# Filler matmuls on the tensor engine around the last routing steps, before the expert phase

A Trainium2 kernel in raw Bass, reviewed for correctness before it was run.

## The reference

~~~python
import jax, jax.numpy as jnp
from jax import lax
import numpy as np
D_MODEL = 1024
BATCH = 1
SEQ = 128
DEPTH = 1
DEC_BATCH = 1
DEC_SEQ = 512
PAST_LEN = 128
GRID_W = 64
MIX_W = D_MODEL
LRU_W = MIX_W // 2
LRU_BLOCKS = 8
LRU_BS = LRU_W // LRU_BLOCKS
LRU_CONV = 4
LRU_PAD_L = 2
LRU_PAD_R = 1
RGLRU_C = 8.0
GLA_W = MIX_W - LRU_W
GLA_HEADS = 4
GLA_DV = GLA_W // GLA_HEADS
GLA_DK = GLA_DV // 2
GLA_QK = GLA_HEADS * GLA_DK
GLA_RANK = 16
GLA_TAU = 16.0
GLA_CHUNK = 64
N_GROUPS = 4
EXP_PER_GROUP = 4
N_EXPERTS = N_GROUPS * EXP_PER_GROUP
TOP_K_IN_GROUP = 2
D_EXPERT = 256
EPS = 1e-6
IN_SIZES = (LRU_W, LRU_W, GLA_QK, GLA_QK, GLA_W, GLA_W, 2 * GLA_RANK)
IN_SPLITS = tuple(int(s) for s in np.cumsum(IN_SIZES)[:-1])
IN_COLS = int(sum(IN_SIZES))
kernel_name = "hybrid_lru_gla_hmoe_diffusion_step"
def rmsnorm(x, g):
    x32 = x.astype(jnp.float32)
    y = x32 * lax.rsqrt(jnp.mean(x32 * x32, axis=-1, keepdims=True) + EPS)
    return (y * g.astype(jnp.float32)).astype(x.dtype)
def centred_conv(x, w, b):
    L = x.shape[-2]
    pad = [(0, 0)] * (x.ndim - 2) + [(LRU_PAD_L, LRU_PAD_R), (0, 0)]
    xp = jnp.pad(x, pad)
    y = b.astype(x.dtype)
    for j in range(LRU_CONV):
        y = y + xp[..., j:j + L, :] * w[j].astype(x.dtype)
    return y
def rglru_scan(x, logit_r, logit_i, lam, h0, reverse):
    log_a = RGLRU_C * jax.nn.sigmoid(logit_r) * jax.nn.log_sigmoid(lam.astype(jnp.float32))
    a = jnp.exp(log_a)
    bterm = jnp.sqrt(-jnp.expm1(2.0 * log_a)) * jax.nn.sigmoid(logit_i) * x
    idx = -1 if reverse else 0
    bterm = bterm.at[:, idx].add(a[:, idx] * h0)
    def comb(e1, e2):
        a1, b1 = e1
        a2, b2 = e2
        return a1 * a2, a2 * b1 + b2
    _, h = lax.associative_scan(comb, (a, bterm), reverse=reverse, axis=1)
    h_fin = h[:, 0] if reverse else h[:, -1]
    return h, h_fin
def gla_scan(q, k, v, logg, s0):
    B, H, T, _ = q.shape
    N = T // GLA_CHUNK
    rs = lambda t: t.reshape(B, H, N, GLA_CHUNK, t.shape[-1])
    q, k, v, logg = rs(q), rs(k), rs(v), rs(logg)
    b = jnp.cumsum(logg, axis=3)
    b_ref = b[:, :, :, GLA_CHUNK // 2 - 1:GLA_CHUNK // 2, :]
    b_last = b[:, :, :, -1:, :]
    att = jnp.einsum('bhnid,bhnjd->bhnij', q * jnp.exp(b - b_ref), k * jnp.exp(b_ref - b))
    mask = jnp.tril(jnp.ones((GLA_CHUNK, GLA_CHUNK), dtype=bool))
    att = jnp.where(mask, att, 0.0)
    o_intra = jnp.einsum('bhnij,bhnjv->bhniv', att, v)
    q_in = q * jnp.exp(b)
    kv = jnp.einsum('bhnjd,bhnjv->bhndv', k * jnp.exp(b_last - b), v)
    decay = jnp.exp(b_last[:, :, :, 0, :])
    def step(s, inp):
        q_c, kv_c, d_c = inp
        o = jnp.einsum('bhid,bhdv->bhiv', q_c, s)
        return d_c[..., None] * s + kv_c, o
    s_fin, o_inter = lax.scan(step, s0, (jnp.moveaxis(q_in, 2, 0), jnp.moveaxis(kv, 2, 0),
                                         jnp.moveaxis(decay, 2, 0)))
    o = o_intra + jnp.moveaxis(o_inter, 0, 2)
    return o.reshape(B, H, T, v.shape[-1]), s_fin
def mixer(h, on_grid, s_lru, s_gla, w_in, conv_w, conv_b, lru_wr, lru_br, lru_wi, lru_bi, lru_lam,
          gla_wg, gla_bg, gla_norm_g, w_out):
    B, T, _ = h.shape
    dt = h.dtype
    f32 = jnp.float32
    z = jnp.einsum('btd,de->bte', h, w_in)
    xl, yl, q, k, v, og, gdn = jnp.split(z, IN_SPLITS, axis=-1)
    if on_grid:
        rows = T // GRID_W
        xc = centred_conv(xl.reshape(B, rows, GRID_W, LRU_W), conv_w, conv_b).reshape(B, T, LRU_W)
    else:
        xc = centred_conv(xl, conv_w, conv_b)
    xc = xc.astype(f32)
    xb = xc.reshape(B, T, LRU_BLOCKS, LRU_BS)
    lr = jnp.einsum('btnc,sncd->sbtnd', xb, lru_wr.astype(f32)).reshape(2, B, T, LRU_W) \
        + lru_br.astype(f32)[:, None, None, :]
    li = jnp.einsum('btnc,sncd->sbtnd', xb, lru_wi.astype(f32)).reshape(2, B, T, LRU_W) \
        + lru_bi.astype(f32)[:, None, None, :]
    s_lru = s_lru.astype(f32)
    h_f, sf_f = rglru_scan(xc, lr[0], li[0], lru_lam[0], s_lru[:, 0], False)
    h_b, sf_b = rglru_scan(xc, lr[1], li[1], lru_lam[1], s_lru[:, 1], True)
    lru_out = jax.nn.gelu(yl) * (h_f + h_b).astype(dt)
    new_lru = jnp.stack([sf_f, sf_b], axis=1)
    heads = lambda t, d: t.reshape(B, T, GLA_HEADS, d).transpose(0, 2, 1, 3).astype(f32)
    qh = heads(q, GLA_DK) * (GLA_DK ** -0.5)
    kh = heads(k, GLA_DK)
    vh = heads(v, GLA_DV)
    glog = jnp.einsum('btsr,srk->sbtk', gdn.reshape(B, T, 2, GLA_RANK).astype(f32), gla_wg.astype(f32)) \
        + gla_bg.astype(f32)[:, None, None, :]
    glog = jax.nn.log_sigmoid(glog) / GLA_TAU
    g_f = heads(glog[0], GLA_DK)
    g_b = heads(glog[1], GLA_DK)
    s_gla = s_gla.astype(f32)
    o_f, S_f = gla_scan(qh, kh, vh, g_f, s_gla[:, 0])
    fl = lambda t: jnp.flip(t, axis=2)
    o_b, S_b = gla_scan(fl(qh), fl(kh), fl(vh), fl(g_b), s_gla[:, 1])
    o = o_f + fl(o_b)
    o = o * lax.rsqrt(jnp.mean(o * o, axis=-1, keepdims=True) + EPS) * gla_norm_g.astype(f32)
    o = o.transpose(0, 2, 1, 3).reshape(B, T, GLA_W).astype(dt) * jax.nn.silu(og)
    new_gla = jnp.stack([S_f, S_b], axis=1)
    out = jnp.einsum('bte,ed->btd', jnp.concatenate([lru_out, o], axis=-1), w_out)
    return out, new_lru, new_gla
def hier_moe(h, router_gw, router_gb, router_ew, router_eb, exp_w13, exp_w2):
    B, T, D = h.shape
    dt = h.dtype
    xt = h.reshape(B * T, D)
    lg = (xt @ router_gw + router_gb).astype(jnp.float32)
    pg = jax.nn.softmax(lg, axis=-1)
    gsel = jnp.argmax(lg, axis=-1)
    pg_sel = jnp.take_along_axis(pg, gsel[:, None], axis=1)[:, 0]
    le = (xt @ router_ew + router_eb).astype(jnp.float32).reshape(B * T, N_GROUPS, EXP_PER_GROUP)
    le_sel = jnp.take_along_axis(le, gsel[:, None, None], axis=1)[:, 0]
    pe = jax.nn.softmax(le_sel, axis=-1)
    topv, topi = lax.top_k(pe, TOP_K_IN_GROUP)
    topv = topv / jnp.sum(topv, axis=-1, keepdims=True)
    w_grp = jnp.sum(jax.nn.one_hot(topi, EXP_PER_GROUP, dtype=jnp.float32) * topv[..., None], axis=1)
    gate = (jax.nn.one_hot(gsel, N_GROUPS, dtype=jnp.float32)[:, :, None]
            * (pg_sel[:, None] * w_grp)[:, None, :]).reshape(B * T, N_EXPERTS).astype(dt)
    hid = jnp.einsum('nd,edf->nef', xt, exp_w13)
    a, bgl = jnp.split(hid, 2, axis=-1)
    act = jax.nn.silu(a) * bgl * gate[:, :, None]
    out = jnp.einsum('nef,efd->nd', act, exp_w2)
    return out.reshape(B, T, D)
def block(x, mod, on_grid, s_lru, s_gla, norm1_g, w_in, conv_w, conv_b, lru_wr, lru_br, lru_wi, lru_bi,
          lru_lam, gla_wg, gla_bg, gla_norm_g, w_out, norm2_g, router_gw, router_gb, router_ew, router_eb,
          exp_w13, exp_w2):
    shift1, scale1, gate1, shift2, scale2, gate2 = jnp.split(mod.astype(x.dtype), 6, axis=-1)
    h = rmsnorm(x, norm1_g) * (1.0 + scale1) + shift1
    mix, new_lru, new_gla = mixer(h, on_grid, s_lru, s_gla, w_in, conv_w, conv_b, lru_wr, lru_br, lru_wi,
                                  lru_bi, lru_lam, gla_wg, gla_bg, gla_norm_g, w_out)
    x = x + gate1 * mix
    h = rmsnorm(x, norm2_g) * (1.0 + scale2) + shift2
    x = x + gate2 * hier_moe(h, router_gw, router_gb, router_ew, router_eb, exp_w13, exp_w2)
    return x, new_lru, new_gla
def setup_inputs(seed: int = 0) -> dict:
    key = jax.random.key(seed)
    ks = jax.random.split(key, 32)
    nrm = lambda k, shape, s: jax.random.normal(k, shape, jnp.float32) * s
    a0 = jax.random.uniform(ks[16], (DEPTH, 2, LRU_W), jnp.float32, 0.9, 0.999)
    s = a0 ** (1.0 / RGLRU_C)
    lam = jnp.log(s) - jnp.log1p(-s)
    return {
        "x_prompt": nrm(ks[0], (BATCH, SEQ, D_MODEL), 1.0),
        "x_sample": nrm(ks[1], (DEC_BATCH, DEC_SEQ, D_MODEL), 1.0),
        "state_lru": nrm(ks[2], (DEC_BATCH, DEPTH, 2, LRU_W), 0.5),
        "state_gla": nrm(ks[3], (DEC_BATCH, DEPTH, 2, GLA_HEADS, GLA_DK, GLA_DV), 0.3),
        "c": nrm(ks[4], (DEC_BATCH, D_MODEL), 1.0),
        "c_ctx": nrm(ks[5], (D_MODEL,), 1.0),
        "ada_w": nrm(ks[6], (DEPTH, D_MODEL, 6 * D_MODEL), 0.5 * D_MODEL ** -0.5),
        "ada_b": nrm(ks[7], (DEPTH, 6 * D_MODEL), 0.02),
        "norm1_g": 1.0 + nrm(ks[8], (DEPTH, D_MODEL), 0.02),
        "w_in": nrm(ks[9], (DEPTH, D_MODEL, IN_COLS), D_MODEL ** -0.5),
        "conv_w": nrm(ks[10], (DEPTH, LRU_CONV, LRU_W), LRU_CONV ** -0.5),
        "conv_b": nrm(ks[11], (DEPTH, LRU_W), 0.02),
        "lru_wr": nrm(ks[12], (DEPTH, 2, LRU_BLOCKS, LRU_BS, LRU_BS), LRU_BS ** -0.5),
        "lru_br": nrm(ks[13], (DEPTH, 2, LRU_W), 0.02),
        "lru_wi": nrm(ks[14], (DEPTH, 2, LRU_BLOCKS, LRU_BS, LRU_BS), LRU_BS ** -0.5),
        "lru_bi": nrm(ks[15], (DEPTH, 2, LRU_W), 0.02),
        "lru_lam": lam,
        "gla_wg": nrm(ks[17], (DEPTH, 2, GLA_RANK, GLA_QK), GLA_RANK ** -0.5),
        "gla_bg": nrm(ks[18], (DEPTH, 2, GLA_QK), 0.02),
        "gla_norm_g": 1.0 + nrm(ks[19], (DEPTH, GLA_DV), 0.02),
        "w_out": nrm(ks[20], (DEPTH, MIX_W, D_MODEL), MIX_W ** -0.5),
        "norm2_g": 1.0 + nrm(ks[21], (DEPTH, D_MODEL), 0.02),
        "router_gw": nrm(ks[22], (DEPTH, D_MODEL, N_GROUPS), D_MODEL ** -0.5),
        "router_gb": nrm(ks[23], (DEPTH, N_GROUPS), 0.01),
        "router_ew": nrm(ks[24], (DEPTH, D_MODEL, N_EXPERTS), D_MODEL ** -0.5),
        "router_eb": nrm(ks[25], (DEPTH, N_EXPERTS), 0.01),
        "exp_w13": nrm(ks[26], (DEPTH, N_EXPERTS, D_MODEL, 2 * D_EXPERT), D_MODEL ** -0.5),
        "exp_w2": nrm(ks[27], (DEPTH, N_EXPERTS, D_EXPERT, D_MODEL), D_EXPERT ** -0.5),
        "final_g": 1.0 + nrm(ks[28], (D_MODEL,), 0.02),
    }
def reference(x_prompt, x_sample, state_lru, state_gla, c, c_ctx, ada_w, ada_b, norm1_g, w_in, conv_w,
              conv_b, lru_wr, lru_br, lru_wi, lru_bi, lru_lam, gla_wg, gla_bg, gla_norm_g, w_out, norm2_g,
              router_gw, router_gb, router_ew, router_eb, exp_w13, exp_w2, final_g):
    yp = x_prompt
    ys = x_sample
    Bp = x_prompt.shape[0]
    new_lru = []
    new_gla = []
    for l in range(DEPTH):
        lp = dict(norm1_g=norm1_g[l], w_in=w_in[l], conv_w=conv_w[l], conv_b=conv_b[l], lru_wr=lru_wr[l],
                  lru_br=lru_br[l], lru_wi=lru_wi[l], lru_bi=lru_bi[l], lru_lam=lru_lam[l], gla_wg=gla_wg[l],
                  gla_bg=gla_bg[l], gla_norm_g=gla_norm_g[l], w_out=w_out[l], norm2_g=norm2_g[l],
                  router_gw=router_gw[l], router_gb=router_gb[l], router_ew=router_ew[l],
                  router_eb=router_eb[l], exp_w13=exp_w13[l], exp_w2=exp_w2[l])
        mod_ctx = (jax.nn.silu(c_ctx) @ ada_w[l] + ada_b[l])[None, None, :]
        mod_lat = (jax.nn.silu(c) @ ada_w[l] + ada_b[l])[:, None, :]
        z_lru = jnp.zeros((Bp, 2, LRU_W), jnp.float32)
        z_gla = jnp.zeros((Bp, 2, GLA_HEADS, GLA_DK, GLA_DV), jnp.float32)
        yp, s_l, s_g = block(yp, mod_ctx, False, z_lru, z_gla, **lp)
        new_lru.append(s_l)
        new_gla.append(s_g)
        ys, _, _ = block(ys, mod_lat, True, state_lru[:, l], state_gla[:, l], **lp)
    y_prompt = rmsnorm(yp, final_g)
    y_sample = rmsnorm(ys, final_g)
    state_lru_new = jnp.stack(new_lru, axis=1)
    state_gla_new = jnp.stack(new_gla, axis=1)
    return (y_prompt, y_sample, state_lru_new, state_gla_new)
_drawn_inputs = setup_inputs
def setup_inputs(seed=0):
    import zlib
    import numpy as np
    out = dict(_drawn_inputs(seed))
    spreads = {}
    factors = {'state_gla': 8.0,
     'lru_br': 8.0,
     'lru_bi': 7.092,
     'gla_bg': 6.551,
     'gla_norm_g': 8.0,
     'norm2_g': 5.157,
     'router_gb': 8.0,
     'router_eb': 8.0,
     'final_g': 2.748}
    for name, (base, spread) in spreads.items():
        noise = np.random.default_rng([zlib.crc32(name.encode()), seed]).standard_normal(out[name].shape)
        drawn = base * np.exp(spread * noise) if base else spread * noise
        out[name] = __import__('jax').numpy.asarray(drawn.astype(out[name].dtype))
    for name, factor in factors.items():
        out[name] = (out[name] * factor).astype(out[name].dtype)
    return out
~~~

## The kernel before

This version passed the check below.

Parts that the change does not touch are left out, as marked.

~~~python
from contextlib import ExitStack
import concourse.bass as bass
from concourse import mybir
F32 = mybir.dt.float32
I32 = mybir.dt.int32
U32 = mybir.dt.uint32
ALU = mybir.AluOpType
ACT = mybir.ActivationFunctionType
AX = mybir.AxisListType
P = 128
EPS = 1e-6
GRID_W = 64
CHUNK = 64
RGLRU_C = 8.0
GLA_TAU = 16.0
def hybrid_step(nc, x_prompt, x_sample, state_lru, state_gla, c, c_ctx, ada_w, ada_b, norm1_g, w_in,
                conv_w, conv_b, lru_wr, lru_br, lru_wi, lru_bi, lru_lam, gla_wg, gla_bg, gla_norm_g,
                w_out, norm2_g, router_gw, router_gb, router_ew, router_eb, exp_w13, exp_w2, final_g,
                y_prompt, y_sample, state_lru_new, state_gla_new):
    D = x_sample.shape[2]
    NS = x_sample.shape[1]
    NP = x_prompt.shape[1]
    N = NS + NP
    KD = D // P
    NT = N // P
    ST = NS // P
    LW = lru_br.shape[2]
    LC = LW // P
    LB = lru_wr.shape[3]
    HEADS, DK, DV = state_gla.shape[3:]
    QK = HEADS * DK
    QT = QK // P
    RANK = gla_wg.shape[2]
    NC = N // CHUNK
    SC = NS // CHUNK
    NG = router_gw.shape[2]
    NE = router_ew.shape[2]
    EG = NE // NG
    DE = exp_w2.shape[2]
    DC = DE // P
    CAP = P - 32
    NOV = 2 * N // (CAP + 1)
    NU = NE + NOV
    NW = EG
    PAD = GRID_W + 3
    PADS = NS // GRID_W * PAD
    XLP = PADS + NP + 3
# ... lines 48 to 50 left out
    rows_d = nc.dram_tensor("mod_rows", [8 * D], F32).ap()
    h2_d = nc.dram_tensor("h2_rows", [N, D], F32).ap()
    xacc_d = nc.dram_tensor("residual_rows", [N, D], F32).ap()
    ctx = ExitStack()
    with ctx:
        def sb(name, shape, dt=F32):
            return ctx.enter_context(nc.sbuf_tensor(name, shape, dt))
        def sem(name):
            return ctx.enter_context(nc.semaphore(name))
        W_WORDS = KD * 512
# ... lines 61 to 67 left out
        TMPW = 12 * N + LC * XLP + LC * N + XLP + 16 * P
# ... lines 69 to 92 left out
        NST = 8
        S = tmp[:, o0:o0 + 4 * NST * DV].rearrange("p (g c v) -> p g c v", g=4, c=NST)
# ... lines 95 to 126 left out
        NB = len(block_cols)
# ... lines 128 to 134 left out
        NSM = 89
# ... lines 136 to 144 left out
        rows_t = sb("rows_t", [8 * KD, P])
        sg0 = sb("sg0", [P, 4, DV])
        sfin = sb("sfin", [P, 4, DV])
        adrow = [s[:, :, :].rearrange("p g v -> p (g v)") for s in (sg0, sfin)]
        eps = sb("eps", [P, 1])
        zero = sb("zero", [P, P])
        ident = sb("ident", [P, P])
        ones = sb("ones", [P, P])
        before = sb("before", [P, P])
# ... lines 154 to 203 left out
        FIN, FAR = 1024, 4096
# ... lines 205 to 223 left out
        ps = ctx.enter_context(nc.psum_tensor("ps", [P, 3, 1024], F32))
        ms = ctx.enter_context(nc.psum_tensor("ms", [P, 2, 512], F32))
# ... lines 226 to 265 left out
        RING = 3
# ... lines 267 to 400 left out
        SMALL = 16 * len(sm_parts)
        BIASES = 16 * 12
# ... lines 403 to 424 left out
        def _(sp):
# ... lines 426 to 473 left out
            for s in range(2):
                for t in range(QT):
                    sp.dma_start(sg0[:, 2 * t + s, :], state_gla[0, 0, s, 2 * t:2 * t + 2].rearrange("h k v -> (h k) v")) \
                        .then_inc(sg_in, 16)
            load_piece("wo0")
# ... lines 479 to 560 left out
        def _(pool):
# ... lines 562 to 567 left out
            nc.gpsimd.memset(gd[:, 0:KD * 32], 0.0).then_inc(cs_zero, 1)
            link(nc.gpsimd.memset(ident[:, :], 0.0))
            nc.gpsimd.affine_select(out=ident[:, :], in_=ident[:, :], compare_op=ALU.not_equal, fill=1.0, base=0,
                                    pattern=[[-1, P]], channel_multiplier=1).then_inc(consts, 1)
            nc.gpsimd.memset(eps[:, :], EPS)
# ... lines 573 to 587 left out
            link(nc.gpsimd.memset(mask[CHUNK:P, 1, 0:CHUNK], 0.0))
            nc.gpsimd.iota(numbers[:, :], pattern=[[1, P]], base=0, channel_multiplier=0, allow_small_or_imprecise_dtypes=True)
            nc.gpsimd.iota(thresholds[:, :], pattern=[[P, NT]], base=0, channel_multiplier=0, allow_small_or_imprecise_dtypes=True)
            nc.gpsimd.memset(slot_tok[:, :], 0)
            nc.gpsimd.iota(tokid[:, :], pattern=[[P, NT]], base=-N, channel_multiplier=1, allow_small_or_imprecise_dtypes=True) \
                .then_inc(consts, 1)
            wait_taken(pool, "g3")
# ... lines 595 to 692 left out
        def _(act):
            A = nc.scalar.activation
# ... lines 695 to 961 left out
        def _(pe):
            mm = nc.tensor.matmul
            def start(name):
                if name in turned_keys:
# ... lines 966 to 976 left out
            def wide(dst, lhsT, rhs, first, last):
                for d, r in zip(halves(dst), halves(rhs)):
                    i = mm(d, lhsT, r, start=first, stop=last)
                return i
            pe.wait_ge(consts, 1)
            pe.wait_ge(small_in, SMALL + 16)
            nc.tensor.transpose(ms[:, 0, 0:NSM], sm_in[0:NSM, :], ident[0:NSM, 0:NSM])
            nc.tensor.transpose(ms[:, 0, P:P + 6 * KD], adab_in, ident[0:6 * KD, 0:6 * KD]).then_inc(smt_ready, 1)
            def modulation(j):
                dst = start(f"ad{j}")
# ... lines 987 to 992 left out
                for k in range(KD):
                    r = 32 * (k % 4)
                    i = mm(dst[r:r + 32, 0:512], vec[:, k, :], w[:, k, :], start=(k < 4), stop=(k >= 4), skip_group_check=True)
                i.then_inc(product_ready, 1)
            def turn_modulation(j):
                dst = start(f"aT{j}")
                wait_taken(pe, f"ad{j}")
                for m in range(4):
                    i = nc.tensor.transpose(dst[:, m * P:(m + 1) * P], adrow[modulations.index(j) % 2][:, m * P:(m + 1) * P], ident[:, :])
                i.then_inc(product_ready, 1)
            def two_of(f, j):
# ... lines 1004 to 1006 left out
            def turn_input(k, dst, ts):
                for t in ts:
                    pe.wait_ge(xhat_ready, t + 1)
                    i = nc.tensor.transpose(dst[:, t * P:(t + 1) * P], xhat[:, t, k * P:(k + 1) * P], ident[:, :])
                if ts[-1] == NT - 1:
                    i.then_inc(product_ready, 1)
# ... lines 1013 to 1030 left out
            def gates(ch, s):
                pe.wait_ge(conv_ready, ch + 1)
                for w in range(2):
                    wide(start(f"lr{ch}{s}{w}"), lruw[:, w, s, ch, :], xc[:, ch, :], True, True).then_inc(product_ready, 1)
            def values(t):
                dst = start(f"v{t}")
                w = weights("v")
                for k in range(KD):
                    i = mm(dst[:, 0:512], hT[:, k, t * P:(t + 1) * P], w[:, k, :], start=(k == 0), stop=(k == KD - 1))
                i.then_inc(product_ready, 1)
            def project_xl(t, ks):
# ... lines 1042 to 1064 left out
            project_xl(1, range(6, KD))
            project_xl(2, range(4, KD))
            pe.wait_ge(lruw_in, 16 * 8)
            gates(0, 0)
            gates(0, 1)
            project("xl3", weights("xl"), 3 * P)
            gates(1, 0)
            gates(1, 1)
            two_of(modulation, 4)
            pe.wait_ge(gdw_in, 16)
            pe.wait_ge(hT_ready, 2)
            dst = start("gd")
            for k in range(KD):
                r = 32 * (k % 4)
                for d, x in zip(halves(dst), halves(hT[:, k, :])):
                    i = mm(d[r:r + 2 * RANK, :], wgd[:, k, :], x, start=(k < 4), stop=(k >= 4), skip_group_check=True)
            i.then_inc(product_ready, 1)
            wait_tile(pe, "qk", QT)
            project("k0", weights("qk"), QK)
            pe.wait_ge(bias_in, BIASES)
            wait_taken(pe, "gd")
            for g in range(4):
                col = (g % 2) * QK + (g // 2) * P
                wide(start(f"g{g}"), wgb[:, col:col + P], gd[:, :], True, True).then_inc(product_ready, 1)
            two_of(turn_modulation, 4)
            wait_tile(pe, "qk", QT + 1)
            project("k1", weights("qk"), QK + P)
            for ch in (2, 3):
                gates(ch, 0)
                gates(ch, 1)
            wait_tile(pe, "qk", 0)
            project("q0", weights("qk"), 0)
            wait_tile(pe, "qk", 1)
            project("q1", weights("qk"), P)
            two_of(modulation, 6)
            for i in range(4):
                wait_tile(pe, "v", i)
            values(0)
            two_of(turn_modulation, 6)
            values(1)
            two_of(modulation, 8)
            values(2)
            two_of(turn_modulation, 8)
            values(3)
            two_of(modulation, 10)
            values(4)
            two_of(turn_modulation, 10)
            for g in range(4):
                r = 3 * (g % 2)
                tt = g // 2
                pe.wait_ge(kd_ready, g + 1)
                dst = start(f"kT{g}")
                for t in range(NT):
                    i = nc.tensor.transpose(dst[:, t * P:(t + 1) * P], gt[:, r + 2, t * P:(t + 1) * P], ident[:, :])
                i.then_inc(product_ready, 1)
                pe.wait_ge(qk_ready, g + 1)
                dsts = [start(f"at{g}{hh}") for hh in range(2)]
                for t in range(NT):
                    cols = slice(t * P, (t + 1) * P)
                    for hh in range(2):
                        rows_h = slice(hh * DK, (hh + 1) * DK)
                        i = mm(dsts[hh][:, cols], gt[rows_h, r + 1, cols], gt[rows_h, r, cols], start=True, stop=True)
                        if t == NT - 1:
                            i.then_inc(product_ready, 1)
                wait_tile(pe, "og", g)
                project(f"og{g}", weights("og"), g * P, range(0, KD // 2))
                wait_taken(pe, f"kT{g}")
                if g == 3:
                    pe.wait_ge(mod_out, 3)
                    nc.tensor.transpose(ms[0:8 * KD, 0, 0:P], A2[:, :, :].rearrange("p a k -> p (a k)"), ident[:, :]).then_inc(rowsT, 1)
                    pe.wait_ge(lfin_ready, 8)
                    nc.tensor.transpose(ms[0:8, 0, P:2 * P], lfin[:, :], ident[:, :]).then_inc(lfinT, 1)
                for name, chunks in ((f"kvA{g}", range(SC)), (f"kvB{g}", range(SC, NC))):
                    dst = start(name)
                    for cn in chunks:
                        half = slice((cn % 2) * CHUNK, (cn % 2 + 1) * CHUNK)
                        col = (cn % 2) * 512 + (cn - chunks[0]) // 2 * DV
                        t = cn // 2
                        for hh in range(2):
                            h = 2 * tt + hh
                            i = mm(dst[hh * DK:(hh + 1) * DK, col:col + DV],
                                   kdT[g % 2][half, t * P + hh * DK:t * P + (hh + 1) * DK], v[half, t, h * DV:(h + 1) * DV],
                                   start=True, stop=True)
                    i.then_inc(product_ready, 1)
                project(f"og{g}", weights("og"), g * P, range(KD // 2, KD))
            wait_tile(pe, "yl", 0)
            project("yl0", weights("yl"), 0)
            pe.wait_ge(sg_in, 16 * 4)
            wait_taken(pe, "kvB3")
            pe.wait_ge(qin_ready, 4)
            pe.wait_ge(att_ready, HEADS)
            def attend(t):
                dst = start(f"o{t}")
                cols = slice(t * P, (t + 1) * P)
                for tt in range(HEADS // 2):
                    outs_of = [slice(hh * 512 + tt * DV, hh * 512 + (tt + 1) * DV) for hh in range(2)]
                    for hh in range(2):
                        mm(dst[:, outs_of[hh]], att[:, 2 * tt + hh, cols], v[:, t, (2 * tt + hh) * DV:(2 * tt + hh + 1) * DV],
                           start=True, stop=False, skip_group_check=True)
                    parts = [(s, cn) for s in range(2) for cn in (2 * t, 2 * t + 1)
                             if not (cn >= SC and cn == (SC if s == 0 else NC - 1))]
                    for n, (s, cn) in enumerate(parts):
                        first = cn == (0 if s == 0 else SC - 1)
                        c = (cn % 2) * CHUNK
                        for hh in range(2):
                            rows_h = slice(hh * DK, (hh + 1) * DK)
                            state = sg0[rows_h, 2 * tt + s, :] if first else S[rows_h, 2 * tt + s, state_slot(s, cn), :]
                            i = mm(dst[c:c + CHUNK, outs_of[hh]], qin[rows_h, 2 * tt + s, cn * CHUNK:(cn + 1) * CHUNK], state,
                                   start=False, stop=(n == len(parts) - 1), skip_group_check=True)
                i.then_inc(product_ready, 1)
            def turn_o(t):
                dst = start(f"oT{t}")
                wait_taken(pe, f"o{t}")
                for h in range(HEADS):
                    i = nc.tensor.transpose(dst[:, h * P:(h + 1) * P], otok[:, t % 2, h * DV:(h + 1) * DV], ident[:, :])
                i.then_inc(product_ready, 1)
            for t in range(4):
                if t:
                    wait_tile(pe, "yl", t)
                    project(f"yl{t}", weights("yl"), t * P)
                attend(t)
                if t:
                    turn_o(t - 1)
            attend(4)
            turn_o(3)
            def turn_rows(t, half):
                pe.wait_ge(x1_half, 2 * t + half + 1)
                dst = start(f"hh{t}")
                for k in range(4 * half, 4 * half + 4):
                    i = nc.tensor.transpose(dst[:, k * P:(k + 1) * P], xres[:, t, k * P:(k + 1) * P], ident[:, :])
                i.then_inc(product_ready if half else turned_half, 1)
            def router(t, half):
                if half:
                    wait_taken(pe, f"hh{t}")
                else:
                    pe.wait_ge(rows_half, t + 1)
                for k in range(4 * half, 4 * half + 4):
                    i = mm(ms[:, 0, t * (NG + NE):(t + 1) * (NG + NE)], h2T[:, t % 2, k, :], rwA[:, 0 if t < ST else 1, k, :],
                           start=(k == 0), stop=(k == KD - 1), skip_group_check=True)
                if half:
                    i.then_inc(logits_ready, 1)
            def rank(t):
                pe.wait_ge(choice, t + 1)
                dst = ms[:, 1, 128 + t * NE:128 + (t + 1) * NE]
                i = mm(dst, before[:, :], r16[:, 2, t, :], start=True, stop=(t == 0), skip_group_check=True)
                if t:
                    i = mm(dst, ones[:, :], csum[:, t - 1, :], start=False, stop=True, skip_group_check=True)
                i.then_inc(ranks, 1)
            def table(t):
                pe.wait_ge(placed, t + 1)
                for n in range(2):
                    i = mm(ms[:, 1, 256:256 + NE], sel_a[:, n, t, :], tok_sel[:, n, t, :], start=(n == 0), stop=(n == 1),
                           skip_group_check=True)
                i.then_inc(tables, 1)
            wait_piece(pe, "wo0")
            wait_piece(pe, "wo1")
            pe.wait_ge(rows_t_out, 1)
            pe.wait_ge(lfin_t_out, 1)
            pe.wait_ge(yl_gated, LC)
            def mix(t, half, ks):
                w = weights(f"wo{half}")
                for k in ks:
                    i = mm(product(f"mx{t}")[:, half * 512:(half + 1) * 512], mixT[:, k, t * P:(t + 1) * P], w[:, k, :],
                           start=(k == 0), stop=(k == KD - 1))
                return i
            for t in range(NT):
                wait_taken(pe, f"oT{t}")
                start(f"mx{t}")
                mix(t, 0, range(0, 4))
                if t:
                    turn_rows(t - 1, 0)
                    turn_rows(t - 1, 1)
                if t == 2:
                    pe.wait_ge(ordered, 1)
                if t >= 2:
                    table(t - 2)
                mix(t, 0, range(4, KD)).then_inc(mx_half, 1)
                if t == 0:
                    pe.wait_ge(shift_terms, 1)
                    mm(ms[:, 1, 0:2 * (NG + NE)], ones[:, :], shifted[:, :, :].rearrange("p s n -> p (s n)"), start=True, stop=True) \
                        .then_inc(shift_sums, 1)
                if t:
                    pe.wait_ge(router_ready, 1)
                    router(t - 1, 0)
                    router(t - 1, 1)
                mix(t, 1, range(0, 6))
                if t == 1:
                    pe.wait_ge(summed, 1)
                    mm(ms[:, 1, 384:384 + NE], ones[:, :], csum[:, 0, :], start=True, stop=True, skip_group_check=True)
                if t:
                    rank(t - 1)
                if t == NT - 1:
                    turn_rows(t, 0)
                mix(t, 1, range(6, KD)).then_inc(product_ready, 1)
                if t == 0:
                    turn_o(NT - 1)
            router(NT - 1, 0)
            table(NT - 2)
            turn_rows(NT - 1, 1)
            router(NT - 1, 1)
            rank(NT - 1)
            pe.wait_ge(summed, 2)
            mm(ps[:, 1, 512:512 + NE], ones[:, :], csum[:, NT - 1, :], start=True, stop=True, skip_group_check=True).then_inc(counted, 1)
            table(NT - 1)
            def gates_by_place():
                pe.wait_ge(gates_placed, 1)
                for n in range(2 * NT):
                    i = mm(ps[:, 1, 544:544 + 2 * NE], sel_a[:, n // NT, n % NT, :],
                           gate_sel[:, n // NT, n % NT, :, :].rearrange("p h e -> p (h e)"), start=(n == 0),
                           stop=(n == 2 * NT - 1), skip_group_check=True)
                i.then_inc(gate_table, 1)
            def turn_x(u):
                b = u % 2
                pe.wait_ge(gx_in[u % 3], 16 * (u // 3 + 1))
                if u:
                    pe.wait_ge(x_taken, u)
                for k in range(KD):
                    i = nc.tensor.transpose(ps[:, 0, k * P:(k + 1) * P], gx[:, u % 3, k * P:(k + 1) * P], ident[:, :])
                    if u == 0 and k == KD // 2 - 1:
                        i.then_inc(first_turned, 1)
                i.then_inc(x_turned, 1)
            def hidden(u, ks):
                b = u % 2
                if u == 0:
                    pe.wait_ge(first_taken, 1)
                else:
                    pe.wait_ge(x_taken, u + 1)
                own, shared = block_loads(u)
                pe.wait_ge(e13_in[load_slot[own]], 16 * (own // 4 + 1))
                if shared is not None:
                    pe.wait_ge(e13_in[load_slot[shared]], 16 * (shared // 4 + 1))
                if u >= 2:
                    pe.wait_ge(act_ready, u - 1)
                for k in ks:
                    if u == 0 and k == KD // 2:
                        pe.wait_ge(x_taken, 1)
                    if shared is None:
                        i = mm(ms[:, b, :], xgT[:, b, k, :], e13[load_slot[own]][:, k, :], start=(k == 0), stop=(k == KD - 1))
                        continue
                    for r in range(0, P, 32):
                        w = e13[load_slot[own if r < CAP else shared]]
                        i = mm(ms[r:r + 32, b, :], xgT[:, b, k, r:r + 32], w[:, k, :], start=(k == 0), stop=(k == KD - 1),
                               skip_group_check=True)
                if k == KD - 1:
                    i.then_inc(hid, 1)
            def turn_a(u):
                b = u % 2
                pe.wait_ge(act_ready, u + 1)
                if u:
                    pe.wait_ge(a_taken, u)
                for k in range(DC):
                    i = nc.tensor.transpose(ps[:, 1, k * P:(k + 1) * P], act_sb[:, b, k * P:(k + 1) * P], ident[:, :])
                i.then_inc(a_turned, 1)
            def output(u):
                b = u % 2
                pe.wait_ge(a_taken, u + 1)
                own, shared = block_loads(u)
                pe.wait_ge(e2_in[load_slot[own]], 16 * (own // 4 + 1))
                if shared is not None:
                    pe.wait_ge(e2_in[load_slot[shared]], 16 * (shared // 4 + 1))
                for half in range(2):
                    if u:
                        pe.wait_ge(y_taken, 2 * u - 1 + half)
                    cols = slice(half * 512, (half + 1) * 512)
                    for k in range(DC):
                        if shared is None:
                            i = mm(ps[:, 2, cols], aT[:, b, k, :], e2[load_slot[own]][:, k, cols], start=(k == 0), stop=(k == DC - 1))
                            continue
                        for r in range(0, P, 32):
                            w = e2[load_slot[own if r < CAP else shared]]
                            i = mm(ps[r:r + 32, 2, cols], aT[:, b, k, r:r + 32], w[:, k, cols], start=(k == 0), stop=(k == DC - 1),
                                   skip_group_check=True)
                    i.then_inc(y_done, 1)
            turn_x(0)
            hidden(0, range(KD))
            turn_x(1)
            gates_by_place()
            for u in range(NB):
                if u + 1 < NB:
                    hidden(u + 1, range(0, KD // 2))
                turn_a(u)
                if u + 2 < NB:
                    turn_x(u + 2)
                if u + 1 < NB:
                    hidden(u + 1, range(KD // 2, KD))
                output(u)
            pe.wait_ge(moe_done, 1)
            n_over = pe.value_load(eidi[0:1, NOV:NOV + 1], min_val=0, max_val=NOV)
            with pe.If(n_over > 0):
                pe.wait_ge(ov["sel"], 1)
                for n in range(2 * NT):
                    m = mm(ms[:, 1, 0:2 * NOV], ov_sel_a[:, n, :], ov_sel_b[:, n, :], start=(n == 0), stop=(n == 2 * NT - 1))
                m.then_inc(ov["tab"], 1)
                with pe.Fori(0, NOV) as i:
                    with pe.If(n_over > i):
                        pe.wait_ge(ov["gx"], (i + 1) * 32)
                        for k in range(KD):
                            m = nc.tensor.transpose(ps[:, 0, k * P:(k + 1) * P], gx[:, 0, k * P:(k + 1) * P], ident[:, :])
                        m.then_inc(ov["xT"], 1)
                        pe.wait_ge(ov["w"], (i + 1) * 32)
                        pe.wait_ge(ov["xg"], i + 1)
                        for k in range(KD):
                            m = mm(ms[:, 0, :], xgT[:, 0, k, :], e13[0][:, k, :], start=(k == 0), stop=(k == KD - 1))
                        m.then_inc(ov["hid"], 1)
                        pe.wait_ge(ov["act"], i + 1)
                        for k in range(DC):
                            m = nc.tensor.transpose(ps[:, 1, k * P:(k + 1) * P], act_sb[:, 0, k * P:(k + 1) * P], ident[:, :])
                        m.then_inc(ov["aT"], 1)
                        pe.wait_ge(ov["at"], i + 1)
                        for half in range(2):
                            for k in range(DC):
                                m = mm(ps[:, 2, half * 512:(half + 1) * 512], aT[:, 0, k, :], e2[0][:, k, half * 512:(half + 1) * 512],
                                       start=(k == 0), stop=(k == DC - 1))
                        m.then_inc(ov["y"], 1)
                        pe.wait_ge(ov["out"], (i + 1) * 48)
                        pe.sem_inc(ov_turns, 1)
                    pe.nop()
        @block.vector
        def _(dve):
            V = nc.vector
            tt_, ts_, stt = V.tensor_tensor, V.tensor_scalar, V.scalar_tensor_tensor
            n_chain = [0]
            def chain(ins):
                n_chain[0] += 1
                ins.then_inc(dve_chain, 1)
            def settle():
                dve.wait_ge(dve_chain, n_chain[0])
            def link(ins):
                chain(ins)
                settle()
            def ready(name):
                dve.wait_ge(product_ready, made[name])
                return product(name)
            dve.wait_ge(smt_ready, 1)
            chain(V.tensor_copy(adab[:, :], ms[:, 0, P:P + 6 * KD]))
            V.tensor_copy(smT[:, :], ms[:, 0, 0:NSM]).then_inc(smt_out, 1)
            dve.wait_ge(roots, 1)
            link(V.reciprocal(st[:, 0, :], st[:, 2, :]))
            for t in range(NT):
                ts_(xhat[:, t, :], xres[:, t, :], st[:, 0, t:t + 1], None, ALU.mult).then_inc(xhat_ready, 1)
            def take_mod(j):
                src = ready(f"aT{j}")[:, 0:512].rearrange("p (m r s) -> p m s r", m=4, r=4)[:, :, 0:2, :]
                dst = xb[:, :, :] if j == "x" else mod[:, 4 * j:4 * j + 4, :]
                V.tensor_reduce(dst, src, AX.X, ALU.add).then_inc(took["D"], 1)
            def add_bias(a, b):
                wait_taken(dve, f"aT{b // 4 - 1}")
                for s in range(2):
                    chain(tt_(mod[:, a:b, s], mod[:, a:b, s], adab[:, a:b], ALU.add))
                settle()
            def first_scale(j):
                a = 4 * (j - 2)
                take_mod(j)
                add_bias(KD + a, KD + a + 4)
                for s in range(2):
                    i = stt(A1[:, a:a + 4, s], mod[:, KD + a:KD + a + 4, s], 1.0, smT[:, N1 + a:N1 + a + 4], ALU.add, ALU.mult)
                    if s == 0:
                        chain(i)
                i.then_inc(mod_out, 1)
                settle()
                dve.wait_ge(mod_out, j - 1)
            def take_xT(k):
                src = ready(f"xT{k}")
                ts_(hT[:, k, 0:NS], src[:, 0:NS], A1[:, k, 0:1], None, ALU.mult)
                ts_(hT[:, k, NS:N], src[:, NS:N], A1[:, k, 1:2], None, ALU.mult).then_inc(took["D"], 1)
            def keep_xT(k):
                V.tensor_copy(hT[:, k, :], ready(f"xT{k}")[:, 0:N]).then_inc(took["D"], 1)
            def scale_xT(k):
                wait_taken(dve, f"xT{k}")
                ts_(hT[:, k, 0:NS], hT[:, k, 0:NS], A1[:, k, 0:1], None, ALU.mult)
                ts_(hT[:, k, NS:N], hT[:, k, NS:N], A1[:, k, 1:2], None, ALU.mult).then_inc(late_scaled, 1)
            dve.wait_ge(smt_out, 1)
            keep_xT(5)
            keep_xT(7)
            first_scale(2)
            take_xT(1)
            take_xT(3)
            dve.wait_ge(smt_out, 1)
            dve.wait_ge(lam_exp, 1)
            link(ts_(lam[:, 2, :], lam[:, 1, :], 2.0, None, ALU.add))
            link(V.reciprocal(lam[:, 3, :], lam[:, 2, :]))
            link(tt_(lam[:, 2, :], lam[:, 1, :], lam[:, 3, :], ALU.mult))
            link(tt_(lam[:, 3, :], lam[:, 2, :], lam[:, 2, :], ALU.mult))
            link(ts_(lam[:, 4, :], lam[:, 3, :], 1 / 17, 1 / 15, ALU.mult, ALU.add))
            for n in (13, 11, 9, 7, 5, 3, 1):
                link(tt_(lam[:, 4, :], lam[:, 4, :], lam[:, 3, :], ALU.mult))
                link(ts_(lam[:, 4, :], lam[:, 4, :], 1 / n, None, ALU.add))
            link(tt_(lam[:, 4, :], lam[:, 4, :], lam[:, 2, :], ALU.mult))
            link(ts_(lam[:, 5, :], smT[:, LAM:LAM + 8], 0.0, None, ALU.min))
            link(stt(lam[:, 5, :], lam[:, 4, :], -2.0, lam[:, 5, :], ALU.mult, ALU.add))
            chain(ts_(lam[:, 3, :], lam[:, 5, :], RGLRU_C / 2, None, ALU.mult))
            ts_(lam[:, 4, :], lam[:, 5, :], -RGLRU_C / 4, None, ALU.mult).then_inc(lam_ready, 1)
            first_scale(3)
            scale_xT(5)
            scale_xT(7)
            take_mod(0)
            take_mod(1)
            add_bias(0, KD)
            dve.wait_ge(cs_zero, 2)
            for s in range(2):
                i = V.tensor_copy(shc[:, :, s], mod[:, 0:KD, s])
                if s == 0:
                    chain(i)
            i.then_inc(shift_ready, 1)
            take_mod("x")
            wait_taken(dve, "aTx")
# ... lines 1470 to 1476 left out
            M = XLP - 3
# ... lines 1478 to 1583 left out
            def carry(g):
# ... lines 1585 to 1589 left out
                seq = list(range(SC)) if s == 0 else list(range(SC - 1, -1, -1))
                state = sg0[:, g, :]
                dve.wait_ge(qin_ready, g + 1)
                for a, b in zip(seq[:-1], seq[1:]):
# ... lines 1594 to 2012 left out
_INS = ['x_prompt', 'x_sample', 'state_lru', 'state_gla', 'c', 'c_ctx', 'ada_w', 'ada_b', 'norm1_g', 'w_in',
# ... lines 2014 to 2016 left out
_OUTS = ['x_prompt', 'x_sample', 'state_lru', 'state_gla']
def kernel(**inputs):
# ... lines 2019 to 2024 left out
    for name in _INS:
        a = _np.ascontiguousarray(inputs[name])
        arrays[f"in_{name}_dram"] = a
        args.append(nc.dram_tensor(f"in_{name}_dram", a.shape, _mybir.dt.from_np(a.dtype), kind="ExternalInput").ap())
    for i, like in enumerate(_OUTS):
        a = inputs[like]
        args.append(nc.dram_tensor(f"out_{i}_dram", a.shape, _mybir.dt.from_np(_np.dtype(a.dtype)), kind="ExternalOutput").ap())
# ... lines 2032 to 2035 left out
~~~

## The change

Between the end of the output projection and the first expert block, the tensor engine mostly waits for routing decisions made elsewhere. The change fills two of these waits with matmuls whose results nobody uses, three before the last `rank` and six after the last `table`, so that the array stays active and its clock does not drop before the expert matmuls. The filler multiplies the identity by the state tile `sg0`, which is already on chip. It writes to columns of `ms` beyond those that hold the routing logits.

~~~diff
--- before.py
+++ after.py
@@ -1261,12 +1261,18 @@
             router(NT - 1, 0)
             table(NT - 2)
             turn_rows(NT - 1, 1)
             router(NT - 1, 1)
+            def keep_going(n):
+                for _ in range(n):
+                    mm(ms[:, 0, P:4 * P], ident[:, :], sg0[:, 0:3, :].rearrange("p g v -> p (g v)"), start=True, stop=True,
+                       skip_group_check=True)
+            keep_going(3)
             rank(NT - 1)
             pe.wait_ge(summed, 2)
             mm(ps[:, 1, 512:512 + NE], ones[:, :], csum[:, NT - 1, :], start=True, stop=True, skip_group_check=True).then_inc(counted, 1)
             table(NT - 1)
+            keep_going(6)
             def gates_by_place():
                 pe.wait_ge(gates_placed, 1)
                 for n in range(2 * NT):
                     i = mm(ps[:, 1, 544:544 + 2 * NE], sel_a[:, n // NT, n % NT, :],
~~~

## The check

The check is the build for the chip, then a run in the instruction-level simulator with its race detector on. The run must end, and the outputs must be finite and agree with the reference within bounds. The ways it can end:

A. it passes
B. a data race: two accesses to the same memory (SBUF, PSUM or DRAM) that nothing orders, a PSUM bank conflict among them
C. a semaphore race: a wait that different increments can meet, or an increment or clear that is not ordered with a wait and can change what the wait sees
D. deadlock or hang: instructions wait on each other for ever, whether the build finds the cycle, the simulator stops, or the run times out
E. NaN or inf turns up in an output or on the way
F. wrong values: finite, but they differ from the reference by more than the check allows
G. a read of memory that was never written or still holds another tile's data, or an access out of bounds
H. the build refuses the kernel: no space, an operand or instruction that the hardware rules do not allow, or a check of the builder such as low-precision accumulation
I. the chip stops the program with an error

## The review, before the run

**Layout.** N = 640 and NT = 5. `ps` is [128, 3, 1024] fp32 (12 KiB per partition) and `ms` is [128, 2, 512] (4 KiB). Together they fill all 16 KiB of PSUM, so `ms[:, 0, :]` is exactly one 2 KiB bank.

With NG + NE = 20, the logits of tile t sit in columns 20t to 20t+19 of that bank. Tile 4 has columns 80 to 99. The filler writes `ms[:, 0, P:4 * P]`, columns 128 to 511. The bytes are disjoint, but the bank and all four quadrants are the same.

**Operands.** `ident` is [128, 128] and the moving operand is 3 × 128 = 384 columns. The output is 384 fp32 columns inside one bank, so shape and size are legal. `ident` has been ready since `consts`.

`sg0` was loaded by four DMAs. The tensor engine waited for them with `pe.wait_ge(sg_in, 16 * 4)` before `attend`. Other engines only read `sg0` in the code shown, and each slot covers all 128 partitions, so no unwritten bytes are read.

**Semaphores.** The filler increments nothing and waits for nothing. No count changes, and no new cycle of waits can arise.

**Written bits.** Each filler uses `start=True`, which clears the bits of the whole bank. The last group there, `router(NT - 1, 1)`, has issued its `stop` at k = 7, so no partial sum is open. `hidden(0)` starts its own group in `ms[:, 0, :]` afterwards, on the same in-order engine. Values are not disturbed by this route.

**Second call, `keep_going(6)`.** It comes after `rank(NT - 1)`, whose first line is `pe.wait_ge(choice, t + 1)`, here 5. The choice for tile 4 is computed from its logits, so their read should have ended. The outstanding table result is in `ms[:, 1, 256:256 + NE]`, another bank, and the count is in `ps`. This call looks safe.

**First call, `keep_going(3)`: least trust.** It directly follows `router(NT - 1, 1)`, whose last matmul does `i.then_inc(logits_ready, 1)`. That increment releases the engine that reads columns 80 to 99 of `ms[:, 0]`. PSUM is closed to GpSimd, so the reader is the vector or scalar engine.

On the tensor queue the next three instructions write the same bank with no wait between. The first wait that implies the read is over, `choice` ≥ 5, is inside `rank(NT - 1)`, after the three fillers. Three 384-column matmuls take at least 3 × 160 ns at 2.4 GHz, counting one pass each. The reader wakes inside that span.

The version before never did this. `router(t)` writes this bank only after `rank(t - 1)` has waited for `choice` ≥ t, so the read of tile t−1 came first. Some of its other splits also follow banks. `turn_rows` signals after four 128-column blocks, and the last count goes to `ps[:, 1, 512:...]` although `ms` bank 1 has free columns.

The Trainium skill's PSUM page says that two engines on one bank and quadrant at once raise a collision even at different columns. Disjoint columns are therefore no defence. Calling the filler after `rank(NT - 1)` has waited for `choice` would order it.

**What could save it.** The reader's code is in the part left out. Nothing it does can hold back the fillers, because they wait for nothing after the router's matmul. It passes only if the check compares byte ranges and not banks.

**Numerics.** The filler's results are never read. `sg0` is finite, so no NaN arises.

Chances: A 16%, B 76%, C 1%, D 1%, E 1%, F 2%, G 1%, H 1%, I 1%.

Forecast: B

## The result

The version failed with a data race.

~~~text
PsumBankConflict: PSUM bank conflict (core 0): DVE READ(ms) and the earlier PE WRITE(ms) both use PSUM bank 6, partitions 0-31, and nothing orders them: the earlier instruction is PE instruction #984 and engine DVE is only synchronized with PE instructions through #981. Two engines may not access one 2048-byte PSUM bank within the same 32-partition quadrant at the same time, reads included and whether or not their bytes overlap (here partitions 0-127 on PE and 0-127 on DVE): the bank is one single-ported RAM per partition and the hardware does not arbitrate. On trn2 the NEFF runs to completion and NRT reports TRAINIUM_NC_ERROR_TYPE_PSUM_COLLISION (NRT_EXEC_COMPLETED_WITH_ERR, code 1004), a colliding read can return corrupted data and a colliding Activation or DVE write is mostly dropped; measured for every pairing of a PE write, an Activation read or write and a DVE read or write in one block, clean across quadrants and across banks. Order the two with a semaphore wait, or put them on different banks. (neuron-cc's scheduler fences such pairs, in a pass concourse does not run; Tile serializes the accesses to each PSUM bank.)
Prior Instruction I-2777 :  PE Matmult out=[dt.float32@ms_set+128:[[1024, 128], [1, 384]]] in=[dt.float32@sg0_set:[[512, 128], [1, 384]], dt.float32@ident_set:[[128, 128], [1, 128]]] start_tensor_calc=True stop_tensor_calc=True tile_size=(128, 128) tile_position=(0, 0) 
Current Instruction I-4431 : DVE TensorScalarPtr wait:S[logits_ready]>=5 out=[dt.float32@tmp_set+14176:[[15623, 128], [1, 20]]] in=[dt.float32@ms_set+80:[[1024, 128], [1, 20]], dt.float32@rt_set+14:[[40, 128], [1, 1]], dt.float32@tmp_set+6228:[[15623, 128], [1, 20]]] op0=AluOpType.mult reverse0=False op1=AluOpType.add reverse1=False apply_transpose=False is_tensor_scalar_addr=False is_scalar_tensor_tensor=True is_tensor_tensor_scan=False negate_second_output=False  update:S[dve_chain]++1
~~~

## The repair

A later version passed the same check. Against the failing version:

~~~diff
--- before.py
+++ after.py
@@ -1258,19 +1258,19 @@
                 mix(t, 1, range(6, KD)).then_inc(product_ready, 1)
                 if t == 0:
                     turn_o(NT - 1)
             router(NT - 1, 0)
             table(NT - 2)
             turn_rows(NT - 1, 1)
             router(NT - 1, 1)
             def keep_going(n):
                 for _ in range(n):
-                    mm(ms[:, 0, P:4 * P], ident[:, :], sg0[:, 0:3, :].rearrange("p g v -> p (g v)"), start=True, stop=True,
+                    mm(ps[:, 2, 0:3 * P], ident[:, :], sg0[:, 0:3, :].rearrange("p g v -> p (g v)"), start=True, stop=True,
                        skip_group_check=True)
             keep_going(3)
             rank(NT - 1)
             pe.wait_ge(summed, 2)
             mm(ps[:, 1, 512:512 + NE], ones[:, :], csum[:, NT - 1, :], start=True, stop=True, skip_group_check=True).then_inc(counted, 1)
             table(NT - 1)
             keep_going(6)
             def gates_by_place():
                 pe.wait_ge(gates_placed, 1)
~~~

## Why

**The fault.** The filler added by the change writes `ms[:, 0, P:4 * P]`. The routing logits of all five tiles lie in the same 2 KiB bank, at columns 0 to 99 of `ms[:, 0, :]`. The bytes are disjoint, but the bank and the partitions are the same.

`ps` holds 3 × 1024 fp32 per partition, which is six banks, 0 to 5. `ms[:, 0, :]` is therefore bank 6, the bank in the message.

**Order of events.** `router(NT - 1, 1)` ends with `i.then_inc(logits_ready, 1)`. It is the fifth such increment, one per tile. The vector engine's instruction waits on `S[logits_ready]>=5` and then reads `ms_set+80`, 20 columns wide. That is tile 4, since 4 × 20 = 80.

On the tensor engine, `keep_going(3)` follows at once, with no wait before or between its matmuls. The first later wait that could imply the read is over is `pe.wait_ge(choice, t + 1)` inside `rank(NT - 1)`. It comes after the fillers.

**The numbers in the message.** The vector engine is synchronized with the tensor engine through #981, and the prior instruction is #984. If #981 is the router matmul that carries the fifth increment, the next three tensor-engine instructions in the code are the three fillers, so #984 is the third. The printed prior instruction agrees: output at `ms_set+128`, 384 columns, inputs `sg0_set` and `ident_set`. Nothing orders those writes against the read, in either direction.

**The repair.** One line changes. The filler's output moves from `ms[:, 0, P:4 * P]` to `ps[:, 2, 0:3 * P]`. These 384 columns lie in the first half of `ps[:, 2, :]`, which is bank 4. The read of bank 6 now meets no filler, so the pair is removed and not merely hidden from the checker. The operands, both call sites and all semaphores are unchanged.

**Why the new place is free.** The last three results started in the ring are `mx4`, `hh3` and `hh4`. The routers have waited for `hh3` and `hh4` to be taken, through `wait_taken(pe, f"hh{t}")`. `turn_rows(NT - 1, 1)` waits for `x1_half` ≥ 10, which by its name covers the second half of `mx4`. Its increments are in lines left out. Whichever of the three had the last slot, its reader appears to be done before the first filler. Afterwards `output(0)` overwrites the slot on the same in-order engine with `start=(k == 0)` and only then signals `y_done`. The repaired version passed the same check.

**Not settled.** The tool stopped at the first conflict, so no run shows whether `keep_going(6)` was also unordered in `ms`. Calling the first fillers after the `choice` wait while keeping them in `ms` should also order this pair, but that was not run. No run shows whether the fillers keep the array's clock up.

## On a chip

Harm on a chip is likely whenever the vector engine's read overlaps the fillers, which are queued directly behind the matmul that releases it. The Trainium skill's PSUM page reports, as measured on trn2, that a tensor-engine write and a vector-engine read in one bank and quadrant collide even at disjoint columns: the run ends with status 1004 and colliding reads mostly get wrong data, a smaller share of it for smaller reads. Here the data read are 20 columns of routing logits. No chip run of this kernel is shown.

## The review in hindsight

The forecast was right, and so was the place. The deciding step was to follow `i.then_inc(logits_ready, 1)` to what the tensor queue does next: "the next three instructions write the same bank with no wait between". The review then found that the first protecting wait, `choice`, stands after the fillers. It also compared with the earlier order, in which `rank(t - 1)` waits before `router(t)` touches the bank again, and this showed that the change broke an existing guard.

One step was closed too lightly. "Other engines only read `sg0` in the code shown" does not mention that `adrow` is a view of `sg0` and `sfin`, so the filler's operand shares memory with the modulation rows. The use of `adrow` in `turn_modulation` lies well before `pe.wait_ge(sg_in, 16 * 4)`, and the repair keeps the operand and passed, so nothing came of it.

The statement that `keep_going(6)` "looks safe" was neither confirmed nor refuted by the run.

## What to carry to other kernels

When matmuls are added only to keep the tensor engine busy, treat their output as a real PSUM write and ask which engine may be reading or writing that bank at that moment. Free columns in a bank are not free space: an access by another engine elsewhere in the same bank and quadrant collides if it overlaps in time. Look above all at what is queued directly behind a matmul that signals a reader, and find the wait that shows the read is over. If that wait comes later, move the added matmuls behind it or look for another bank, and check there that a wait shows its last result has been taken, that no accumulation group is open in it, and that its next use starts afresh.
